# A change to a kernel

A Trainium2 kernel in raw Bass. Each change is traced through the code before it is run; then its result is given, and at the end why.

## The inputs

From the reference program:

~~~python
D_MODEL = 1024
BATCH = 1
SEQ = 256
DEPTH = 2
HEAD_DIM = 64
ROPE_THETA = 10000.0
A_Q_HEADS = 8
A_KV_HEADS = 2
A_WINDOW = 128
A_BLOCK = 128
B_Q_HEADS = 8
B_Q_RANK = 256
B_IDX_HEADS = 8
B_IDX_DIM = HEAD_DIM
B_TOPK_MAX = 256
B_QBLOCK = 128
C_HEADS = 16
C_BLOCK = 256
C_TOPK = 3
C_QCHUNK = 16
D_FF = 4 * D_MODEL
N_EVEN = (DEPTH + 1) // 2
N_ODD = DEPTH // 2
DN_ALPHA = (2 * DEPTH) ** 0.25
DN_BETA = (8 * DEPTH) ** -0.25
LN_EPS = 1e-5
RMS_EPS = 1e-6
AB_WIDTHS = (A_Q_HEADS * HEAD_DIM, A_KV_HEADS * HEAD_DIM, A_KV_HEADS * HEAD_DIM,
             B_Q_RANK, HEAD_DIM, HEAD_DIM, B_IDX_DIM, B_IDX_HEADS)
AB_IN_WIDTH = sum(AB_WIDTHS)
AB_MIX_WIDTH = (A_Q_HEADS + B_Q_HEADS) * HEAD_DIM
C_WIDTH = C_HEADS * HEAD_DIM
N_A_LAYERS = DEPTH // 2
N_B_LAYERS = DEPTH - N_A_LAYERS
HGRN_EXPAND = 128
HGRN_HEADS = D_MODEL // HGRN_EXPAND
HGRN_DK = HGRN_EXPAND
HGRN_DV = D_MODEL // HGRN_HEADS
HGRN_CHUNK = 64
MLA_HEADS = 16
MLA_NOPE = 128
MLA_ROPE = 64
MLA_V = 128
def setup_inputs(seed=0):
    out = dict(first_inputs(seed))
    for name, value in second_inputs(seed + 1).items():
        if name != "x":
            out[name + "_2"] = value
    return out
def setup_inputs(seed=0):
    import zlib
    import numpy as np
    out = dict(_drawn_inputs(seed))
    spreads = {}
    factors = {'ab_q_norm': 8.0,
     'ab_sinks': 6.295,
     'hgrn_norm_2': 3.351,
     'hgrn_g_norm_2': 4.693,
     'mla_norm_2': 8.0,
     'mla_q_norm_2': 8.0,
     'kv_in_norm_2': 8.0,
     'kv_norm_2': 8.0,
     'final_norm_2': 8.807,
     'mlp_norm_2': 4.258}
    for name, (base, spread) in spreads.items():
        noise = np.random.default_rng([zlib.crc32(name.encode()), seed]).standard_normal(out[name].shape)
        drawn = base * np.exp(spread * noise) if base else spread * noise
        out[name] = __import__('jax').numpy.asarray(drawn.astype(out[name].dtype))
    for name, factor in factors.items():
        out[name] = (out[name] * factor).astype(out[name].dtype)
    return out
~~~

## The kernel

This version passes the check below. Parts that the changes do not touch are left out, as marked.

~~~python
import math
import concourse.bass as bass
from concourse import mybir
from contextlib import ExitStack
D = 1024
SEQ = 256
P = 128
TT = SEQ // P
KT = D // P
HD = 64
D_FF = 4 * D
HEADS_A, KV_A, HEADS_B, HEADS_C = 8, 2, 8, 16
# ... lines 13 to 15 left out
MLA_HEADS, NOPE, ROPE = 16, 128, 64
# ... lines 17 to 39 left out
NCOLS = _at
BARE_LEVELS = (6, 7)
LEVELS = 8
N_CONST = 4 + LEVELS
# ... lines 44 to 55 left out
HTF = 0
ADAW = HTF + 2048
# ... lines 58 to 62 left out
def START_BUF(A, i):
    at = (ADAW, ADAW + D, SCR, SCR + D, SCR + 2 * D, SCR + 3 * D, SCR + 4 * D, SCR + 5 * D)[i % START_BUFS]
    return A[:, at:at + D]
def two_block_kernel(nc, stream, ada_w, ada_b, x, x_t, pos, cols, ln_g, ln_b, sinks, g_norm, final_norm,
# ... lines 67 to 72 left out
    with ctx:
        def sb(name, shape, dt=f32):
            return ctx.enter_context(nc.sbuf_tensor(name, shape, dt))
        def sem(name):
            return ctx.enter_context(nc.semaphore(name))
# ... lines 78 to 80 left out
        X = sb("X", [P, TT, D])
# ... lines 82 to 84 left out
        A = sb("A", [P, ARENA])
        ident = sb("ident", [P, P])
        perm = sb("perm", [P, P])
        ones = sb("ones", [P, P])
        ident_b = sb("ident_b", [P, P], bf16)
        causal_b = sb("causal_b", [P, P], bf16)
        band_b = sb("band_b", [P, P], bf16)
# ... lines 92 to 94 left out
        vec = sb("vec", [P, NCOLS])
        silu_c = sb("silu_c", [P, KT])
# ... lines 97 to 100 left out
        rc = sb("rc", [P, 2])
        sink_r = sb("sink_r", [P, HEADS_A])
        lb_c = sb("lb_c", [P, 2, KT])
# ... lines 104 to 111 left out
        B = [ctx.enter_context(nc.psum_tensor(f"bank{i}", [P, 512], f32)) for i in range(8)]
        def arena(at, *shape):
            n = 1
            for s in shape:
                n *= s
            v = A[:, at:at + n]
            if len(shape) == 2:
                v = v.rearrange("p (a b) -> p a b", a=shape[0])
            return v
        def two(v):
            return v.rearrange("p (a b) -> p a b", a=2)
        hTf = arena(HTF, KT, SEQ)
# ... lines 124 to 130 stand in the diff
        def ada_part(part):
            return arena(ADAW + D * part, D)
        def adas_before(s_, k=0, part=0):
            return (2 * KT + 3 * KT * (s_ - 1) if s_ else 0) + (3 if s_ else 2) * k + part
        N = arena(SCR, TT, D)
        rows = arena(SCR + 2048, 2, D)
        u_f = arena(SCR + 4096, 2, 512)
# ... lines 138 to 140 left out
        AB_QK = SCR
# ... lines 142 to 148 left out
        C_V, C_QK = SCR, SCR + 2048
# ... lines 150 to 155 left out
        L_QN, L_KN, L_QR, L_KR, L_V = 2048, 6144, 10240, 12288, 12544
# ... lines 157 to 162 left out
        m8, iw = arena(AB_MASK + 192, 2, 8), arena(AB_MASK + 208, TT, IDX_HEADS)
        gn_r = A[:, H_GN:H_GN + P]
        def tile_at(base, j):
            return A[:, base + 256 * j:base + 256 * (j + 1)]
        raw_full = [sem(f"raw_full{i}") for i in range(SLOTS)]
        ld_start = [sem(f"ld_start{i}") for i in range(START_BUFS)]
        (hi_done, lo_done, unit_done, fill_done, fill_read, u_ready, v_step, y_done, y_read, rstd_ready,
# ... lines 170 to 182 stand in the diff
         out_ready, stored) = map(sem, (
            "ix_ps", "ix_relu", "ix_used", "chosen", "e_done", "silu_done", "lb_in", "lb_exp", "lv_ps", "lv_used", "s01_done",
            "ho_ps", "ho_sq", "ho_read", "sq_done", "half_ready", "staged", "o_ready", "out_ready", "stored"))
        C_T = {"cq_ab": (R_lo[:, 4:6, :], R_lo[:, 6:8, :]), "cq": (hT_hi[:, 4:6, :], hT_lo[:, 4:6, :]),
               "ckv": (hT_hi[:, 6:8, :], hT_lo[:, 6:8, :])}
        def head(n):
            pp = A[:, HTF + 384 * (n % 2):][:, 0:384], A[:, HTF + 768 + 384 * (n % 2):][:, 0:384]
            if n < 8:
                kv = n // (HEADS_A // KV_A)
                return dict(qk=[(tile_at(AB_QK, n // 2), tile_at(AB_QK, 4 + kv), 64 * (n % 2), HD)],
                            v=[A[:, AB_TOK + 256 * t + 64 * kv:][:, 0:64] for t in range(TT)], dv=HD, mask="band",
                            scale=HD ** -0.5, sink=n, o=tile_at(AB_QK, n // 2), oc=64 * (n % 2), pp=pp,
                            units=(AB + 1, AB + 2, AB + 5 + n // 4))
            if n < 16:
                h = n - 8
                return dict(qk=[(tile_at(AB_QK, 8 + h // 2), tile_at(AB_QK, 6), 64 * (h % 2), HD)],
                            v=[A[:, AB_TOK + 256 * t + 128:][:, 0:64] for t in range(TT)], dv=HD, mask="chosen",
                            scale=HD ** -0.5, sink=None, o=tile_at(AB_QK, 8 + h // 2), oc=64 * (h % 2), pp=pp,
                            units=(AB + 1, AB + 3, AB + 4))
            if n < 32:
                h = n - 16
                q, k = 4 * (h // 4) + (h % 4) // 2, 4 * (h // 4) + 2 + (h % 4) // 2
                return dict(qk=[(tile_at(C_QK, q), tile_at(C_QK, k), 64 * (h % 2), HD)],
                            v=[A[:, C_V + D * t + 64 * h:][:, 0:64] for t in range(TT)], dv=HD, mask="causal",
                            scale=HD ** -0.5, sink=None, o=tile_at(C_QK, q), oc=64 * (h % 2), pp=pp,
                            units=(CU + h // 4, CU + 4 + 2 * (h // 4), CU + 5 + 2 * (h // 4)))
            h = n - 32
            return dict(qk=[(tile_at(L_QN, h), tile_at(L_KN, h), 0, NOPE),
                            (tile_at(L_QR, h // 2), tile_at(L_KR, 0), 64 * (h % 2), ROPE)],
                        v=[A[:, L_V + 2 * D * t + 128 * h:][:, 0:128] for t in range(TT)], dv=128, mask="causal",
                        scale=(NOPE + ROPE) ** -0.5, sink=None, o=tile_at(L_QN, h), oc=0, pp=pp,
# ... lines 214 to 231 left out
        def downs(u0, groups, after=None):
# ... lines 233 to 374 left out
        def _(sp):
            def load(u, s):
                sp.dma_start(raw[:, s, :], stream[u]).then_inc(raw_full[s], 16)
            def load_start(i):
                if i >= START_BUFS:
# ... lines 380 to 395 stand in the diff
            with sp.Fori(1, UNITS // SLOTS) as i:
                for s in range(SLOTS):
                    sp.wait_ge(lo_done, SLOTS * i + (s + 1 - SLOTS))
                    load(SLOTS * i + s, s)
            for u in range(UNITS // SLOTS * SLOTS, UNITS):
                sp.wait_ge(lo_done, u + 1 - SLOTS)
                load(u, u % SLOTS)
            for t in range(TT):
                sp.wait_ge(out_ready, t + 1)
                sp.dma_start(out[t * P:(t + 1) * P, :], N[:, t, :]).then_inc(stored, 16)
            sp.wait_ge(stored, 16 * TT)
        @block.gpsimd
        def _(pool):
            pool.wait_ge(ada_col, 1)
            pool.memset(ada_acc, 0.0).then_inc(pool_zero, 1)
        @block.tensor
        def _(pe):
# ... lines 413 to 430 left out
            def fill(u, part, parts, form, src, reader):
# ... lines 432 to 435 left out
                bank = B[b]
# ... lines 437 to 531 left out
            def qk(k):
                h, bank = head(k), B[4 + k % 2]
# ... lines 534 to 537 left out
                for t in range(TT):
# ... lines 539 to 545 left out
                    else:
                        if t == 1 and h["mask"] == "band":
                            pe.matmul(bank[:, 128:256], ident_b[:, :], band_b[:, :], start=False, stop=False,
                                      skip_group_check=True)
                        m = pe.matmul(bank[:, 256 * t:256 * t + P], ident_b[:, :], causal_b[:, :], start=False, stop=True,
                                      skip_group_check=True)
# ... lines 552 to 559 left out
            def pv(k):
# ... lines 561 to 567 left out
                pe.matmul(B[7][:, dv:2 * dv], pt[:, 2 * P:3 * P], h["v"][1], start=False, stop=True,
                          skip_group_check=True).then_inc(pv_done, 1)
            def mlp(m, u0):
# ... lines 571 to 594 left out
                pe.wait_ge(gate_read, n["gates"])
# ... lines 596 to 614 left out
            def gate(first=False):
                if n["y"]:
                    pe.wait_ge(y_read, n["y"] - 2)
                if first:
                    pe.wait_ge(gate_used, KT)
                acc = gate_r if first else ada_acc[:, 2 * D:3 * D]
                for h in range(2):
                    m = pe.matmul(B[4 + h][:, :], ones[:, :], acc[:, 512 * h:512 * h + 512], start=True, stop=True)
                m.then_inc(gate_ps, 1)
                n["gates"] += 1
            pe.wait_ge(consts_ready, 1)
            for step in STEPS:
                kind, a = step[0], step[1:]
                if kind == "start":
# ... lines 629 to 642 stand in the diff
                    fill(*a[0:6])
                elif kind == "rope":
                    pe.wait_ge(turn_f, n["turn"] + 1)
                    claim(2)
                    buf, w = a[0] + 512 * (n["turn"] % 2), a[3]
                    pe.matmul(B[2][:, 0:w], perm[:, :], A[:, buf:buf + w], start=True, stop=True).then_inc(turn_ps, 1)
                    n["turn"] += 1
                    held[2] = (roped, n["turn"])
                elif kind == "turn2":
                    n["c"] += 1
                    pe.wait_ge(o_ready, n["c"])
                    t2 = two(a[0])
# ... lines 655 to 659 left out
                elif kind == "index":
                    h = a[0]
                    if h == 0:
                        pe.wait_ge(*ready[(AB + 3, 0)])
                        pe.wait_ge(*ready[(AB + 4, 1)])
                        pe.wait_ge(gate_read, n["gates"])
# ... lines 666 to 674 left out
                elif kind == "head":
                    k, first, last = a
                    if k == first:
                        pe.wait_ge(gate_read, n["gates"])
# ... lines 679 to 697 left out
                elif kind in ("down", "last"):
                    u, g = a[0], a[1]
                    if kind == "down" and a[2]:
                        if n["y"]:
                            pe.wait_ge(y_read, n["y"])
                        pe.wait_ge(gate_read, n["gates"])
# ... lines 704 to 737 left out
                elif kind == "level":
                    l = a[0]
                    for g in range(2):
                        if l == 0:
                            pe.wait_ge(silu_done, 8)
# ... lines 743 to 746 left out
                        for h in range(4 * g, 4 * g + 4):
                            for t in range(TT):
# ... lines 749 to 751 left out
                                bank = B[6 + g] if l == LEVELS else B[4 + 2 * g + i // 4]
# ... lines 753 to 782 left out
        def _(act):
            n = dict(fill=0, rope=0, pair=0, rstd=0, e=0, x=0, part=0, gates=0)
            def hi(u, s, k):
# ... lines 786 to 788 left out
                act.activation(w_hi[:, s, :], raw[:, s, :], ACT.Copy).then_inc(hi_done, 1)
# ... lines 790 to 794 left out
            def turned(b, j, scale, bias):
# ... lines 796 to 798 left out
                for i in range(4):
                    k = 4 * (j % 2) + i
                    ins = act.activation(hTf[:, k, P * t:P * t + P], B[b][:, P * i:P * i + P], ACT.Identity,
                                         scale=scale[:, k:k + 1], bias=bias[:, k:k + 1])
                ins.then_inc(pair_f, 1)
            def normalise(t, rms):
# ... lines 805 to 808 left out
                act.activation(N[:, t, c], X[:, t, c], ACT.Identity, scale=rstd[:, t:t + 1], bias=bias).then_inc(n_ready, 1)
            def load_ada(s, k, part, i=0):
                act.wait_ge(ada_used, adas_before(s, k - 1, part + 1) if isinstance(i, int) else
                            3 * i + adas_before(s, k - 1, part + 1))
                src = ada_w[s, k + i] if isinstance(i, int) else ada_w[s, i + k]
                act.dma_start(ada_part(part), src[:, D * part:D * part + D]).then_inc(ld_adas[part], 16)
            def ada_begin(s):
# ... lines 816 to 822 stand in the diff
                    act.dma_start(ada_part(part), ada_w[s, 0, :, D * part:D * part + D]).then_inc(ld_adas[part], 16)
            def mlp(m, u0, s_ada):
                f0 = n["fill"]
                def relu(k, kp, u):
# ... lines 827 to 829 left out
                    act.activation(u_f[:, kp, :], B[(f0 + kp) % 2][:, :], ACT.Relu).then_inc(fill_read, 1)
# ... lines 831 to 845 left out
                for k in (PAIRS - 2, PAIRS - 1):
                    relu(k, k % 2, T_unit(u0, k))
                    ahead(T_unit(u0, k))
                    if k < PAIRS - 1:
                        ahead(D_unit(u0, k - 1))
                        if s_ada:
# ... lines 852 to 876 stand in the diff
                        ins.then_inc(pair_f, 1)
# ... lines 878 to 883 stand in the diff
                elif kind == "angles":
                    act.wait_ge(ang_ready, 1)
                    for i, dst in enumerate((sinT, cosT)):
                        ins = act.activation(dst[:, :], arena(ANGLES + SEQ * (2 + i), SEQ), ACT.Sin)
                    ins.then_inc(trig_done, 1)
                elif kind in ("gate", "gate0"):
                    act.wait_ge(gate_ps, n["gates"] + 1)
                    act.wait_ge(y_read, 4 * n["gates"]) if n["gates"] else None
                    for h in range(2):
                        ins = act.activation(gate_r[:, 512 * h:512 * h + 512], B[4 + h][:, :], ACT.Identity,
                                             bias=ones[:, 0:1])
                    ins.then_inc(gate_read, 1)
                    n["gates"] += 1
                    if n["gates"] == 1:
                        act.dma_start(X[:, :, :], x.rearrange("(t p) d -> p t d", p=P)).then_inc(ld_x, 16)
# ... lines 899 to 902 left out
                elif kind == "fill":
                    u, part, parts, form, src, reader, dst = a
# ... lines 905 to 909 left out
                    bank = B[n["fill"] % 2]
# ... lines 911 to 913 left out
                    if reader == "plain":
                        if len(dst.shape) == 3:
                            act.activation(dst, two(bank[:, :]), ACT.Copy).then_inc(fill_read, 1)
                        else:
                            act.activation(dst, bank[:, :], ACT.Copy).then_inc(fill_read, 1)
                    elif reader == "rope":
# ... lines 920 to 923 left out
                        act.activation(A[:, dst + 512 * (r % 2):][:, 0:w], bank[:, 0:w], ACT.Copy).then_inc(turn_f, 1)
                        n["rope"] += 1
                    else:
                        e = A[:, H_E + 512 * (n["e"] % 2):][:, 0:512]
# ... lines 928 to 937 stand in the diff
                        ahead(u)
                elif kind == "turn2":
                    n["pair"] += 1
                    act.wait_ge(pair_ready, n["pair"] - 1)
                    act.wait_ge(pair_turned, n["pair"] - 4)
                    for k in range(2):
                        ins = act.activation(cT_f[:, k, :], B[(n["fill"] + 1) % 2][:, 256 * k:256 * k + 256], ACT.Identity,
                                             scale=vec[:, a[1] + k:a[1] + k + 1], bias=zero8[:, 0:1])
# ... lines 946 to 960 left out
                elif kind == "head":
                    k, first, last = a
                    if k < last:
# ... lines 964 to 968 left out
                        h, bank = head(k), B[4 + k % 2]
# ... lines 970 to 975 left out
                        act.activation(pb[:, 128:384], bank[:, 128:384], ACT.Exp, bias=nb[:, k % 4, 1:2],
                                       scale=h["scale"], accum_out=sm[:, k % 4, 1:2]).then_inc(exp_done, 1)
                    if first <= k - 2 < last:
# ... lines 979 to 981 left out
                        act.activation(head(k - 2)["pp"][1], B[6][:, 0:384], ACT.Copy).then_inc(pt_done, 1)
                elif kind == "turn":
# ... lines 984 to 992 left out
                    act.activation(A[:, at:at + 512], B[j][:, :], ACT.Copy).then_inc(pair_f, 1)
                elif kind == "rows":
# ... lines 995 to 998 left out
                    act.dma_start(rows[:, 0, :], ln_g[layer, j].partition_broadcast(P)).then_inc(ld_row, 16)
                    act.dma_start(rows[:, 1, :], ln_b[layer, j].partition_broadcast(P)).then_inc(ld_row, 16)
                elif kind == "final_row":
                    act.wait_ge(pair_turned, n["pair"] - 4)
                    act.dma_start(rows[:, 0, :], final_norm.partition_broadcast(P)).then_inc(ld_fn, 16)
                elif kind == "down":
                    ahead(a[0])
                elif kind == "bound":
# ... lines 1007 to 1023 left out
                    for t in range(TT):
# ... lines 1025 to 1029 left out
                        if what != "final":
                            if t == 0 and b < 3:
                                act.wait_ge(col_ready, b + 2)
# ... lines 1033 to 1043 left out
                elif kind == "hg_start":
                    act.wait_ge(pair_ready, n["pair"])
                    act.dma_start(A[:, H_E:H_E + LEVELS * P], consts[:, 4 * P:]).then_inc(ld_level, 16)
                    act.dma_start(gn_r, g_norm.partition_broadcast(P)).then_inc(ld_gn, 16)
                    act.dma_start(cosT[:, :], rope_2[:, 0, :]).then_inc(ld_rope2, 16)
                    act.dma_start(sinT[:, :], rope_2[:, 1, :]).then_inc(ld_rope2, 16)
                    act.wait_ge(lb_in, 1)
                    act.activation(tmp_c[:, 2, :], tmp_c[:, 0, :], ACT.Exp)
                    act.activation(tmp_c[:, 3, :], tmp_c[:, 1, :], ACT.Exp).then_inc(lb_exp, 1)
                elif kind == "level" and a[0] == LEVELS:
                    for g in range(2):
                        act.wait_ge(lv_ps, 2 * LEVELS + g + 1)
                        act.activation(A[:, H_S01 + 512 * g:H_S01 + 512 * g + 512], B[6 + g][:, :],
                                       ACT.Copy).then_inc(s01_done, 1)
# ... lines 1058 to 1067 left out
                elif kind == "turn_tile":
                    t = a[0]
                    for j in range(2):
                        n["pair"] += 1
                        act.wait_ge(pair_turned, n["pair"] - 4)
                        act.activation(hTf[:, 4 * j:4 * j + 4, P * t:P * t + P],
                                       B[2 * t + j][:, :].rearrange("p (k s) -> p k s", k=4), ACT.Copy).then_inc(pair_f, 1)
        @block.vector
        def _(v):
            n = dict(step=0, plain=0, rope=0, pair=0, e=0, row=0, n=0, gates=0, x=0, y=0, sq=0, root=0, half=0, f=0, staged=0, u={})
            def link(ins):
                n["step"] += 1
                ins.then_inc(v_step, 1)
                v.wait_ge(v_step, n["step"])
# ... lines 1082 to 1127 left out
            def split_tile(t, hi, lo):
                for j in range(2):
                    c = slice(4 * j, 4 * j + 4)
                    split(hTf[:, c, P * t:P * t + P], hi[:, c, P * t:P * t + P], lo[:, c, P * t:P * t + P])
            def low(u, s):
                v.wait_ge(hi_done, u + 1)
                v.tensor_tensor(w_lo[:, s, :], raw[:, s, :], w_hi[:, s, :], ALU.subtract).then_inc(lo_done, 1)
            def ada(s, k, part):
# ... lines 1136 to 1151 stand in the diff
                def square(k, kp, step, u_free):
                    v.wait_ge(fill_read, k + (p0 + 1))
                    v.tensor_tensor(u_f[:, kp, :], u_f[:, kp, :], u_f[:, kp, :], ALU.mult).then_inc(v_step, 1)
                    v.wait_ge(v_step, step + 1)
                    if u_free is not None:
                        v.wait_ge(unit_done, u_free + 1)
                    v.tensor_copy(u_hi[kp], two(u_f[:, kp, :])).then_inc(v_step, 1)
                    v.wait_ge(v_step, step + 2)
                    v.tensor_tensor(u_lo[kp], two(u_f[:, kp, :]), u_hi[kp], ALU.subtract).then_inc(u_ready, 1)
                def low_ahead(u, i=0):
                    low(4 * i + (u + SLOTS), u % SLOTS)
                square(0, 0, st, None)
                square(1, 1, st + 2, None)
                if s_ada:
                    zero_acc()
                    v.wait_ge(ld_bias, 16 * (s_ada + 1))
                for u in range(u0, u0 + 3):
                    low_ahead(u)
                with v.Fori(0, LOOPS) as i:
                    for j in range(2):
                        square(2 * i + (2 + j), j, 4 * i + (st + 4 + 2 * j), 4 * i + D_unit(u0, j))
                        low_ahead(T_unit(u0, 2 + j), i)
                        if s_ada and j == 0:
                            for part in range(3):
                                c = slice(D * part, D * part + D)
                                v.wait_ge(ld_adas[part], 16 * i + 16 * (KT * (s_ada - 1) + 1))
                                v.wait_ge(ada_used, 3 * i + adas_before(s_ada))
                                v.scalar_tensor_tensor(out=ada_acc[:, c], in0=ada_part(part),
                                                       scalar=silu_c[:, bass.ds(i, 1)], in1=ada_acc[:, c],
                                                       op0=ALU.mult, op1=ALU.add).then_inc(ada_used, 1)
# ... lines 1182 to 1189 left out
                    if T_unit(u0, k) + SLOTS < UNITS:
                        low_ahead(T_unit(u0, k))
                    if k < PAIRS - 1 and D_unit(u0, k - 1) + SLOTS < UNITS:
                        low_ahead(D_unit(u0, k - 1))
# ... lines 1194 to 1202 stand in the diff
            link(v.tensor_tensor(silu_c[:, :], tmp_c[:, 1, :], vec[:, 0:KT], ALU.mult))
# ... lines 1204 to 1217 stand in the diff
                link(v.tensor_copy(cs, ang.bitcast(mybir.dt.int32)))
                link(v.tensor_scalar(ang, cs, rc[:, 0:1], None, ALU.mult))
                for i, quarter in enumerate((0.0, 0.25)):
                    r = arena(ANGLES + SEQ * (2 + i), SEQ)
                    link(v.tensor_scalar(cs, ang, 1.0 / TWO_PI, quarter, ALU.mult, ALU.add))
                    link(v.tensor_scalar(cs, cs, ROUNDER, None, ALU.add))
                    link(v.tensor_scalar(cs, cs, ROUNDER, None, ALU.subtract))
                    link(v.tensor_copy(r, ang))
                    for part in TWO_PI_PARTS:
                        link(v.scalar_tensor_tensor(out=r, in0=cs, scalar=-part, in1=r, op0=ALU.mult, op1=ALU.add))
                    if quarter:
                        link(v.tensor_scalar(r, r, TWO_PI / 4, None, ALU.add))
                    link(v.tensor_scalar(r, r, PI_BELOW, -PI_BELOW, ALU.min, ALU.max))
                r = arena(ANGLES + 2 * SEQ, SEQ)
                v.tensor_scalar(r, r, rc[:, 1:2], None, ALU.mult).then_inc(ang_ready, 1)
            def finish(s):
                v.wait_ge(ada_col, s + 1)
                shift, sc1 = B[3][:, 0:KT], B[3][:, KT:2 * KT]
                if s == 0:
                    link(v.tensor_scalar(sc_c[:, :], sc1, 1.0, None, ALU.add))
                    v.tensor_copy(bi_c[:, :], shift).then_inc(col_ready, 1)
                else:
                    g = vec[:, COL["ln_g"] + KT * (s - 1):COL["ln_g"] + KT * s]
                    b = vec[:, COL["ln_b"] + KT * (s - 1):COL["ln_b"] + KT * s]
                    link(v.tensor_scalar(tmp_c[:, 0, :], sc1, 1.0, None, ALU.add))
                    link(v.tensor_tensor(sc_c[:, :], tmp_c[:, 0, :], g, ALU.mult))
                    link(v.tensor_tensor(tmp_c[:, 1, :], tmp_c[:, 0, :], b, ALU.mult))
                    v.tensor_tensor(bi_c[:, :], tmp_c[:, 1, :], shift, ALU.add).then_inc(col_ready, 1)
            for step in STEPS:
                kind, a = step[0], step[1:]
# ... lines 1248 to 1256 stand in the diff
                    angles()
                elif kind == "gate_sum":
                    v.wait_ge(ld_gate, 16 * (len(gate_bufs) + 1))
                    for i, k in enumerate(a[1:]):
                        v.scalar_tensor_tensor(out=gate_r, in0=gate_w[k], scalar=silu_c[:, k:k + 1], in1=gate_r,
                                               op0=ALU.mult, op1=ALU.add).then_inc(gate_used, 1)
                        v.wait_ge(gate_used, a[0] + i + 1)
                elif kind in ("gate", "gate0"):
                    n["gates"] += 1
                    v.wait_ge(gate_ps, n["gates"])
                    if n["gates"] == 3:
                        zero_acc()
                elif kind == "fill":
                    u, part, parts, form, src, reader, dst = a
                    n["plain"] += reader == "plain"
                    if reader == "plain":
                        n["u"][u] = n["plain"]
                    if reader in ("silu", "forget", "gate"):
                        i = n["e"]
# ... lines 1276 to 1287 stand in the diff
                            gb = gn_r.unsqueeze(1).unsqueeze(1).to_broadcast([P, TT, 2, P])
                            v.tensor_tensor(g4, g4, gb, ALU.mult).then_inc(silu_done, 1)
                        else:
                            f, k = A[:, H_F + 512 * dst:][:, 0:512], A[:, H_K + 512 * dst:][:, 0:512]
                            for q in range(2):
                                c, m = slice(256 * q, 256 * q + 256), 2 * dst + q
                                (link if q else mark)(v.tensor_scalar(
                                    f[:, c], e[:, c], lb_c[:, 1, m:m + 1], lb_c[:, 0, m:m + 1], ALU.mult, ALU.add))
                            v.tensor_scalar(k, f, -1.0, 1.0, ALU.mult, ALU.add).then_inc(silu_done, 1)
                elif kind == "rope":
                    tmp, turned_at, dst, w = a
                    r = n["rope"]
                    n["rope"] += 1
                    v.wait_ge(turn_f, r + 1)
                    v.wait_ge(trig_done, 1)
                    if w == 256:
                        v.wait_ge(ld_rope2, 32)
# ... lines 1305 to 1315 left out
                    v.tensor_tensor(d, d, tb, ALU.add).then_inc(roped, 1)
# ... lines 1317 to 1371 left out
                elif kind == "head":
                    k, first, last = a
                    if k < last:
                        v.wait_ge(s_done, k + 1)
                        h, bank = head(k), B[4 + k % 2]
# ... lines 1377 to 1379 left out
                            link(v.tensor_scalar(mx[:, k % 4, :], mx[:, k % 4, :], h["scale"], None, ALU.mult))
# ... lines 1381 to 1384 left out
                            v.tensor_scalar(nb[:, k % 4, :], mx[:, k % 4, :], -h["scale"], None,
                                            ALU.mult).then_inc(max_done, 1)
# ... lines 1387 to 1401 left out
                elif kind == "bound":
# ... lines 1403 to 1431 left out
                    def stage():
# ... lines 1433 to 1442 left out
                        v.tensor_tensor(hT_lo[:, c, q], hTf[:, c, q], hT_hi[:, c, q], ALU.subtract).then_inc(pair_ready, 1)
                        c = slice(4, 8)
                        split(hTf[:, c, q], hT_hi[:, c, q], hT_lo[:, c, q])
                    def affine(t):
                        if t == 0:
                            n["row"] += 1
                            v.wait_ge(ld_row, 32 * n["row"])
                        link(v.tensor_tensor(X[:, t, :], N[:, t, :], rows[:, 0, :], ALU.mult))
                        v.tensor_tensor(X[:, t, :], X[:, t, :], rows[:, 1, :], ALU.add).then_inc(x_ready, 1)
# ... lines 1452 to 1494 left out
                    if what == "final":
                        v.wait_ge(half_ready, n["half"])
                        v.wait_ge(ld_fn, 16)
# ... lines 1498 to 1509 left out
                    if what != "final":
                        for u in (last_unit + SLOTS - 1, last_unit + SLOTS):
                            low(u, u % SLOTS)
                elif kind == "mlp":
                    mlp(a[0], a[1], a[2])
                elif kind == "hg_start":
                    v.wait_ge(ld_level, 16)
                    link(v.tensor_copy(level_m[:, :, :], arena(H_E, LEVELS, P)))
                    l0, l1 = vec[:, COL["lb"]:COL["lb"] + KT], vec[:, COL["lb"] + KT:COL["lb"] + 2 * KT]
                    link(v.tensor_tensor(tmp_c[:, 2, :], l0, l1, ALU.max))
                    link(v.tensor_tensor(tmp_c[:, 0, :], l0, tmp_c[:, 2, :], ALU.subtract))
                    v.tensor_tensor(tmp_c[:, 1, :], l1, tmp_c[:, 2, :], ALU.subtract).then_inc(lb_in, 1)
                    v.wait_ge(lb_exp, 1)
# ... lines 1523 to 1529 stand in the diff
                        link(v.memset(A[:, H_ST:H_ST + 2048], 0.0))
                    if l == LEVELS:
                        continue
                    W = 4 * SEQ
                    for g in range(2):
# ... lines 1535 to 1537 left out
                        for i in range(2):
                            st = A[:, H_ST + 1024 * g + 512 * i:][:, 0:512].rearrange("p (a b) -> p a b", b=P)
                            ps = B[4 + 2 * g + i][:, :].rearrange("p (a b) -> p a b", b=P)
# ... lines 1541 to 1576 left out
def kernel(**inputs):
# ... lines 1578 to 1620 left out
    cols = np.concatenate([columns(g[k]) for k in (
# ... lines 1622 to 1624 left out
    consts = [i == j, (i // 64 == j // 64) & ((i % 64 + 32) % 64 == j % 64)]
    consts = [m.astype(np.float32) for m in consts]
# ... lines 1627 to 1631 left out
    consts = np.stack(consts, axis=1).reshape(P, N_CONST * P)
# ... lines 1633 to 1662 left out
~~~

## The check

Each version is built for the chip and then run in the instruction-level simulator with its race detector on. The run must end, and the outputs must be finite and agree with the reference within bounds. A version can fail by a data race, a semaphore race, a deadlock, NaN or inf, wrong values, a read of memory that it has not written, or a refusal by the build. The simulator fills memory that was never written with NaN and refuses most reads of bytes that still belong to an earlier tile. The race detector takes semaphore waits and drains, with what follows from them, as order. Queue order serves between TensorE's matmuls and transposes, except in the row-tile case below; on another engine it does not order a compute instruction's write after an earlier compute instruction's read, whatever the distance. It also counts as data races, when nothing orders them, two engines on one PSUM bank and 32-partition quadrant, reads included; two matmuls from different row tiles of one tiling mode into one bank and quadrant; and two Pool instructions in which different Q7 cores both read or both write the same 16 partitions, the cores being counted from each operand's start partition. A wait on an engine's compute instruction covers its earlier compute instructions. Most reads of SBUF or PSUM bytes last written under another tensor's name are refused, padding included.

## Change 1, to the kernel above

~~~diff
--- before.py
+++ after.py
@@ -124,7 +124,8 @@
         cT_f = arena(HTF + 1024, 2, SEQ)
         ada_acc, gate_r = arena(ADAC, 3 * D), arena(GATE, D)
         ANGLES = SCR + 6 * D
-        START_CONSTS = HTF + 3 * 512
+        START_CONSTS = ADAW + 2 * D
+        start_bias = X[0:1, :, :].rearrange("p t d -> p (t d)")
         gate_bufs = [((0, 2), X[:, :, :].rearrange("p t d -> p (t d)")), ((2, 5), arena(ADAW, 3 * D)),
                      ((5, 7), arena(SCR + 2 * D, 2 * D)), ((7, 8), arena(HTF, D))]
         gate_w = [buf[:, D * i:D * i + D] for (k0, k1), buf in gate_bufs for i in range(k1 - k0)]
@@ -170,13 +171,14 @@
          n_ready, pair_turned, pair_f, pair_ready, x_ready) = map(sem, (
             "hi_done", "lo_done", "unit_done", "fill_done", "fill_read", "u_ready", "v_step", "y_done", "y_read",
             "rstd_ready", "n_ready", "pair_turned", "pair_f", "pair_ready", "x_ready"))
+        ld_xt = [sem(f"ld_xt{i}") for i in range(2)]
         ld_adas = [sem(f"ld_ada{i}") for i in range(3)]
-        (ld_const, ld_row, ld_gate, ld_level, ld_bias, ld_sink, ld_vec, ld_pos, ld_x, ld_xt, ld_gn, ld_rope2, ld_fn) = map(sem, (
-            "ld_const", "ld_row", "ld_gate", "ld_level", "ld_bias", "ld_sink", "ld_vec", "ld_pos", "ld_x", "ld_xt", "ld_gn", "ld_rope2",
+        (ld_const, ld_row, ld_gate, ld_level, ld_bias, ld_sink, ld_vec, ld_pos, ld_x, ld_gn, ld_rope2, ld_fn) = map(sem, (
+            "ld_const", "ld_row", "ld_gate", "ld_level", "ld_bias", "ld_sink", "ld_vec", "ld_pos", "ld_x", "ld_gn", "ld_rope2",
             "ld_fn"))
-        (consts_ready, c_exp, ang_ready, trig_done, ada_used, gate_used, acc_zero, pool_zero, ada_col, col_ready, gate_ps, gate_read, turn_f,
+        (consts_ready, bias_col, c_exp, ang_ready, trig_done, ada_used, gate_used, acc_zero, pool_zero, ada_col, col_ready, gate_ps, gate_read, turn_f,
          turn_ps, roped, s_done, max_done, exp_done, t_done, pt_done, pv_done, o_done) = map(sem, (
-            "consts_ready", "c_exp", "ang_ready", "trig_done", "ada_used", "gate_used", "acc_zero", "pool_zero", "ada_col", "col_ready", "gate_ps",
+            "consts_ready", "bias_col", "c_exp", "ang_ready", "trig_done", "ada_used", "gate_used", "acc_zero", "pool_zero", "ada_col", "col_ready", "gate_ps",
             "gate_read", "turn_f", "turn_ps", "roped", "s_done", "max_done", "exp_done", "t_done", "pt_done", "pv_done",
             "o_done"))
         (ix_ps, ix_relu, ix_used, chosen, e_done, silu_done, lb_in, lb_exp, lv_ps, lv_used, s01_done, ho_ps, ho_sq, ho_read, sq_done, half_ready, staged, o_ready,
@@ -380,16 +382,20 @@
                     sp.wait_ge(ada_used, i - START_BUFS + 1)
                 part, k = i // KT, i % KT
                 sp.dma_start(START_BUF(A, i), ada_w[0, k, :, D * part:D * part + D]).then_inc(ld_start[i % START_BUFS], 16)
+            sp.dma_start(vec[:, :], cols).then_inc(ld_vec, 16)
             for i in range(2 * KT):
-                if i == 2 * KT - 3:
-                    load(0, 0)
                 load_start(i)
-            sp.wait_ge(consts_ready, 1)
-            sp.dma_start(hTf, x_t.rearrange("(k p) t -> p k t", p=P)).then_inc(ld_xt, 16)
+            load(0, 0)
+            for j in range(2):
+                sp.dma_start(hTf[:, 4 * j:4 * j + 4, :], x_t[512 * j:512 * j + 512, :].rearrange("(k p) t -> p k t", p=P)).then_inc(
+                    ld_xt[j], 16)
+            sp.dma_start(A[:, START_CONSTS:START_CONSTS + 4 * P], consts[:, 0:4 * P]).then_inc(ld_const, 16)
             load(1, 1)
             load(2, 2)
             sp.wait_ge(ada_used, adas_before(0, KT))
             load(3, 3)
+            sp.wait_ge(bias_col, 1)
+            sp.wait_ge(consts_ready, 2)
             for (k0, k1), buf in gate_bufs[:-1]:
                 sp.dma_start(buf.rearrange("p (k n) -> p k n", n=D),
                              ada_w[0, k0:k1, :, 2 * D:3 * D].rearrange("k p n -> p k n")).then_inc(ld_gate, 16)
@@ -629,14 +635,23 @@
                     n["pair"] = made["h"] = 4
                 elif kind == "finish":
                     claim(3)
+                    if a[0] == 0:
+                        pe.wait_ge(ld_bias, 16)
+                        for j in range(2 * KT):
+                            m = pe.matmul(B[3][:, j:j + 1], start_bias[:, P * j:P * j + P], ones[0:1, 0:1], start=j == 0,
+                                          stop=False, skip_group_check=True)
+                        m.then_inc(bias_col, 1)
                     for j in range(2 * KT):
-                        if j == 0 and a[0] == 0:
-                            pe.wait_ge(ada_used, KT)
-                        elif j == (0 if a[0] else KT):
+                        if a[0] == 0 and j % KT == 0:
+                            pe.wait_ge(ada_used, j + KT)
+                        elif j == 0:
                             pe.wait_ge(ada_used, adas_before(a[0], KT))
-                        m = pe.matmul(B[3][:, j:j + 1], ada_acc[:, P * j:P * j + P], ones[:, 0:1], start=True, stop=True)
+                        m = pe.matmul(B[3][:, j:j + 1], ada_acc[:, P * j:P * j + P], ones[:, 0:1], start=a[0] > 0,
+                                      stop=True, skip_group_check=True)
                     m.then_inc(ada_col, 1)
                     held[3] = (col_ready, a[0] + 1)
+                    if a[0] == 0:
+                        pe.wait_ge(consts_ready, 2)
                 elif kind == "gate0" or kind == "gate" and a[0] == 2:
                     gate(kind == "gate0")
                 elif kind == "fill":
@@ -816,7 +831,7 @@
                 if s == 1:
                     act.wait_ge(pool_zero, 1)
                 else:
-                    act.wait_ge(acc_zero, s + 1)
+                    act.wait_ge(acc_zero, s)
                 act.dma_start(ada_acc[0:1, :], ada_b[s:s + 1, :]).then_inc(ld_bias, 16)
                 for part in range(3):
                     act.wait_ge(ada_used, adas_before(s))
@@ -852,25 +867,19 @@
                             for part in range(3):
                                 load_ada(s_ada, KT - 1, part)
                 n["fill"] += PAIRS
-            act.dma_start(vec[:, :], cols).then_inc(ld_vec, 16)
-            act.dma_start(A[:, START_CONSTS:START_CONSTS + 4 * P], consts[:, 0:4 * P]).then_inc(ld_const, 16)
-            act.dma_start(rc[:, :], rope_cols).then_inc(ld_pos, 16)
-            act.dma_start(A[:, ANGLES:ANGLES + SEQ].bitcast(mybir.dt.int32), pos.partition_broadcast(P)).then_inc(ld_pos, 16)
-            act.dma_start(sink_r[:, :], sinks.partition_broadcast(P)).then_inc(ld_sink, 16)
+            act.dma_start(start_bias, ada_b[0:1, 0:2 * D]).then_inc(ld_bias, 16)
             act.wait_ge(ld_vec, 16)
             act.activation(silu_c[:, :], vec[:, 0:KT], ACT.Exp, scale=-1.0).then_inc(c_exp, 1)
-            act.wait_ge(acc_zero, 1)
-            act.dma_start(ada_acc[0:1, 0:2 * D], ada_b[0:1, 0:2 * D]).then_inc(ld_bias, 16)
-            act.wait_ge(acc_zero, 2)
-            act.dma_start(gate_r[0:1, :], ada_b[0:1, 2 * D:3 * D]).then_inc(ld_gate, 16)
-            act.wait_ge(ld_sink, 16)
+            act.dma_start(rc[:, :], rope_cols).then_inc(ld_pos, 16)
+            act.dma_start(sink_r[:, :], sinks.partition_broadcast(P)).then_inc(ld_sink, 16)
+            act.dma_start(A[:, ANGLES:ANGLES + SEQ].bitcast(mybir.dt.int32), pos.partition_broadcast(P)).then_inc(ld_pos, 16)
             hi(0, 0, 1)
             for step in STEPS:
                 kind, a = step[0], step[1:]
                 if kind == "finish" and a[0] == 0:
-                    act.wait_ge(ld_xt, 16)
                     act.wait_ge(col_ready, 1)
                     for j in range(4):
+                        act.wait_ge(ld_xt[j // 2], 16)
                         for k in (2 * j, 2 * j + 1):
                             ins = act.activation(hTf[:, k, :], hTf[:, k, :], ACT.Identity, scale=sc_c[:, k:k + 1],
                                                  bias=bi_c[:, k:k + 1])
@@ -878,6 +887,9 @@
                     n["pair"] = 4
                     for u in range(1, SLOTS):
                         hi(u, u, 1)
+                    act.wait_ge(acc_zero, 1)
+                    act.dma_start(gate_r[0:1, :], ada_b[0:1, 2 * D:3 * D]).then_inc(ld_gate, 16)
+                    act.wait_ge(ld_sink, 16)
                     act.wait_ge(pair_ready, 4)
                     (k0, _), buf = gate_bufs[-1]
                     act.dma_start(buf, ada_w[0, k0, :, 2 * D:3 * D]).then_inc(ld_gate, 16)
@@ -928,10 +940,10 @@
                         if n["e"] >= 2:
                             act.wait_ge(silu_done, n["e"] - 1)
                         if reader == "silu":
-                            act.activation(dst, bank[:, :], ACT.Copy)
+                            act.activation(dst, bank[:, :], ACT.Copy, scale=0.5)
                         elif reader == "gate":
-                            act.activation(dst, two(bank[:, :]), ACT.Copy)
-                        act.activation(e, bank[:, :], ACT.Exp, scale=-1.0).then_inc(e_done, 1)
+                            act.activation(dst, two(bank[:, :]), ACT.Copy, scale=0.5)
+                        act.activation(e, bank[:, :], ACT.Tanh, scale=0.5).then_inc(e_done, 1)
                         n["e"] += 1
                     n["fill"] += 1
                     if part == parts - 1:
@@ -1136,16 +1148,20 @@
                 c = slice(D * part, D * part + D)
                 if s == 0:
                     v.wait_ge(ld_start[k], 16 * (part + 1))
-                if s:
-                    v.wait_ge(ld_adas[part], 16 * (KT * (s - 1) + k + 1))
+                    if k:
+                        v.wait_ge(ada_used, KT * part + k)
+                        v.scalar_tensor_tensor(out=ada_acc[:, c], in0=START_BUF(A, k), scalar=silu_c[:, k:k + 1],
+                                               in1=ada_acc[:, c], op0=ALU.mult, op1=ALU.add).then_inc(ada_used, 1)
+                    else:
+                        v.tensor_scalar(ada_acc[:, c], START_BUF(A, k), silu_c[:, k:k + 1], None,
+                                        ALU.mult).then_inc(ada_used, 1)
+                    return
+                v.wait_ge(ld_adas[part], 16 * (KT * (s - 1) + k + 1))
                 if k == 0:
                     v.wait_ge(ld_bias, 16 * (s + 1))
-                elif s:
+                else:
                     v.wait_ge(ada_used, adas_before(s, k - 1, part + 1))
-                else:
-                    v.wait_ge(ada_used, KT * part + k)
-                w = ada_part(part) if s else START_BUF(A, k)
-                v.scalar_tensor_tensor(out=ada_acc[:, c], in0=w, scalar=silu_c[:, k:k + 1], in1=ada_acc[:, c],
+                v.scalar_tensor_tensor(out=ada_acc[:, c], in0=ada_part(part), scalar=silu_c[:, k:k + 1], in1=ada_acc[:, c],
                                        op0=ALU.mult, op1=ALU.add).then_inc(ada_used, 1)
             def mlp(m, u0, s_ada):
                 p0, st = n["plain"], n["step"]
@@ -1194,9 +1210,8 @@
                 n["step"], n["plain"] = st, p0 + PAIRS
             def zero_acc():
                 v.memset(ada_acc, 0.0).then_inc(acc_zero, 1)
-            v.memset(ada_acc[:, 0:2 * D], 0.0).then_inc(acc_zero, 1)
             v.memset(zero8[:, :], 0.0)
-            link(v.memset(ones[:, :], 1.0))
+            v.memset(ones[:, :], 1.0).then_inc(consts_ready, 1)
             v.wait_ge(c_exp, 1)
             link(v.tensor_scalar(tmp_c[:, 0, :], silu_c[:, :], 1.0, None, ALU.add))
             link(v.reciprocal(tmp_c[:, 1, :], tmp_c[:, 0, :]))
@@ -1204,14 +1219,6 @@
             for part in range(2):
                 for k in range(KT):
                     ada(0, k, part)
-                if part == 0:
-                    v.wait_ge(ld_const, 16)
-                    cst = arena(START_CONSTS, 4, P)
-                    for i, dst in ((0, ident), (1, perm), (0, ident_b), (2, causal_b), (3, band_b)):
-                        ins = v.tensor_copy(dst[:, :], cst[:, i, :])
-                    ins.then_inc(consts_ready, 1)
-                    v.memset(gate_r, 0.0).then_inc(acc_zero, 1)
-            low(0, 0)
             def angles():
                 ang, cs = arena(ANGLES, SEQ), arena(ANGLES + SEQ, SEQ)
                 v.wait_ge(ld_pos, 32)
@@ -1248,9 +1255,16 @@
                 if kind == "finish":
                     if a[0] == 0:
                         finish(0)
+                        low(0, 0)
                         for j in range(4):
                             c = slice(2 * j, 2 * j + 2)
                             split(hTf[:, c, :], hT_hi[:, c, :], hT_lo[:, c, :])
+                        v.memset(gate_r, 0.0).then_inc(acc_zero, 1)
+                        v.wait_ge(ld_const, 16)
+                        cst = arena(START_CONSTS, 4, P)
+                        for i, dst in ((0, ident), (1, perm), (0, ident_b), (2, causal_b), (3, band_b)):
+                            ins = v.tensor_copy(dst[:, :], cst[:, i, :])
+                        ins.then_inc(consts_ready, 1)
                 elif kind == "rest":
                     low(a[0], a[0] % SLOTS)
                 elif kind == "angles":
@@ -1276,12 +1290,12 @@
                         e = A[:, H_E + 512 * (i % 2):][:, 0:512]
                         n["e"] += 1
                         v.wait_ge(e_done, n["e"])
-                        link(v.tensor_scalar(e, e, 1.0, None, ALU.add))
-                        link(v.reciprocal(e, e))
                         if reader == "silu":
-                            v.tensor_tensor(dst, dst, e, ALU.mult).then_inc(silu_done, 1)
+                            v.scalar_tensor_tensor(out=dst, in0=e, scalar=1.0, in1=dst, op0=ALU.add,
+                                                   op1=ALU.mult).then_inc(silu_done, 1)
                         elif reader == "gate":
-                            link(v.tensor_tensor(dst, dst, two(e), ALU.mult))
+                            link(v.scalar_tensor_tensor(out=dst, in0=two(e), scalar=1.0, in1=dst, op0=ALU.add,
+                                                        op1=ALU.mult))
                             if i == 8:
                                 v.wait_ge(ld_gn, 16)
                             g4 = dst.rearrange("p t (h v) -> p t h v", v=P)
@@ -1523,7 +1537,8 @@
                     link(v.tensor_tensor(tmp_c[:, 0, :], tmp_c[:, 2, :], tmp_c[:, 3, :], ALU.add))
                     link(v.reciprocal(tmp_c[:, 1, :], tmp_c[:, 0, :]))
                     link(v.tensor_tensor(lb_c[:, 0, :], tmp_c[:, 2, :], tmp_c[:, 1, :], ALU.mult))
-                    link(v.tensor_scalar(lb_c[:, 1, :], lb_c[:, 0, :], -1.0, 1.0, ALU.mult, ALU.add))
+                    link(v.tensor_scalar(lb_c[:, 1, :], lb_c[:, 0, :], -0.5, 0.5, ALU.mult, ALU.add))
+                    link(v.tensor_scalar(lb_c[:, 0, :], lb_c[:, 0, :], 0.5, 0.5, ALU.mult, ALU.add))
                 elif kind == "level":
                     l = a[0]
                     if l == 0:
~~~

### Trace

1. The hunks, in order.
   - START_CONSTS moves to ADAW+2D. `start_bias` is a view of X partition 0, and ld_xt becomes two semaphores.
   - New semaphore bias_col.
   - sp now issues vec, 16 start loads, load(0,0), two halves of hTf, and consts, then waits for bias_col and consts_ready 2 before the gate loads.
   - PE finish: sixteen K=1 bias matmuls into B[3], after which the ada matmuls accumulate.
   - ada_begin's acc_zero count drops by one.
   - act prologue: the start bias goes to X, and the small DMAs are reordered.
   - act finish: ld_xt waits per half. The gate_r bias and ld_sink wait are moved here.
   - act and vector readers: Tanh replaces Exp.
   - vector `ada`: the first product is a tensor_scalar. The prologue memset of ada_acc is dropped, and the gate_r memset, consts copies and low(0,0) move.
   - lb_c becomes halved coefficients.

2. START_CONSTS and X. Who else writes ADAW+2D..+512 early? START_BUF uses ADAW, ADAW+D and SCR..SCR+6D. The constant SCR is left out, but ada_part and gate_bufs treat ADAW..ADAW+3D as one 3D block. The next writer is gate buffer (2,5), and sp first does `sp.wait_ge(consts_ready, 2)`, which the last ident/perm/mask copy raises. X is next written by gate buffer (0,2), after `sp.wait_ge(bias_col, 1)`, raised by the last bias matmul. Both reuses are closed.

3. hTf is now loaded without a wait. The old wait protected the consts staged at HTF+1536, which are no longer there. No START_BUF lies in HTF. hTf is 8×256=2048 columns, and ADAW=HTF+2048. Halves: j=0 fills k 0..3, j=1 fills k 4..7. act trips: j=0 touches k 0,1 under ld_xt[0]; j=1 k 2,3 under ld_xt[0]; j=2 k 4,5 under ld_xt[1]; j=3 k 6,7 under ld_xt[1]. All match. The gate buffer (7,8) at HTF is still behind pair_ready 4.

4. sp start loads. Trip i=8 waits ada_used≥1, and i=15 waits ≥8. Vector part 0, k=0..7 raises ada_used to 8 needing only c_exp and ld_start. c_exp needs ld_vec, and vec is the first DMA on sp. Nothing there needs consts or hTf, so no cycle arises.

5. Vector `ada(0,k,part)`. For k=0, tensor_scalar writes ada_acc[:, c] outright, so no zeroing is needed. For k=3, part 1 it waits ada_used≥11, which covers all earlier products. silu_c is ready through `link`. Columns 2D:3D stay unwritten until the Pool memset of the whole ada_acc, after ada_col 1. PE's finish 0 reads only 16×128=2048 columns.

6. Bias in PSUM. Does the start flag leave columns accumulating onto stale data? Bias j=0 has start=True, which by the Trainium skill's PSUM page clears the written bits of bank 3 over the output's quadrants, here all four. Bias j=1..15 has start=False onto clear bits, so it overwrites and sets its column. The ada matmuls have start=False onto set bits, so they add. None of them has start=True for a[0]=0, so no bias is lost. Each s>0 column is complete with one matmul under start=True, as before.

7. Operands of the bias matmul: start_bias[0:1, 128j..] has K=1, M=128, fp32; ones[0:1,0:1] is the moving operand; the output is [128,1]. Row positions: all sixteen start at partition 0 (row tile 0), and the following full-array matmuls also start at row 0. These are not two different row tiles of one mode. `pe.wait_ge(consts_ready, 1)` now covers the ones memset, and `pe.wait_ge(ld_bias, 16)` covers the bias row. The constants ident and perm come under the new `consts_ready, 2` wait at the end of finish 0, before any fill.

8. ada matmul waits: j=0 waits 0+8=8, and j=8 waits 8+8=16, which are the products of the two parts. Correct.

9. Deadlock over the moved work. Vector runs finish(0), which needs ada_col 1, then raises col_ready. low(0,0) needs hi_done 1, which act does before STEPS after raw_full[0]; load(0,0) is issued after the start loads. act then makes hTf and pair_f, and does hi(1..3); raw 3 needs only ada_used 16. Vector splits, zeroes gate_r (acc_zero 1), and waits ld_const, which sp issued long before. act then passes acc_zero 1 and sends the gate_r bias. sp's consts_ready 2 follows from vector and nothing vector awaits there depends on it. PE waits for the same value. No cycle.

10. Counters. acc_zero: previously two prologue raises, now one; ada_begin asks s instead of s+1, so s=2 asks 2, met by the zero_acc after gate_r's. ld_bias still has one DMA for s=0, so 16*(s+1) holds; the second is issued after pool_zero, hence after ada_col and PE's wait. ld_gate: three sp buffers, one act buffer and one bias give 80 = 16*(4+1). consts_ready rises twice, both on vector.

11. The removed `link(v.memset(ones))` and the unlinked zero8 memset: does any engine read them unordered? PE is covered by consts_ready 1. The printed act use of ones is after gate_ps, and of zero8 in turn2; both follow col_ready, a later Vector increment. `link` counts through n["step"], so fewer links keep v_step consistent.

12. sink_r and rc. `angles` waits ld_pos 32, both DMAs. The ld_sink wait is still on act before the attention heads, with later act increments carrying it to vector.

13. Tanh values. silu: dst=0.5x, e=tanh(x/2), and (e+1)·0.5x = x·sigmoid(x). Forget: f = lb+(1−lb)·0.5(1+t) = (0.5−0.5lb)t + (0.5+0.5lb). lb_c[1] is formed first from the old lb_c[0] and linked, then lb_c[0] is rewritten in place and linked. f takes lb_c[1] as multiplier and lb_c[0] as addend, as wanted. k=1−f is unchanged. The loss in 1+t for very negative x is about 1e-7 absolute, harmless here.

14. Order in those readers. act writes dst, then e with e_done; the wait covers the earlier dst write. The gate branch has in0=two(e) and dst both [P,2,256], linked before the gn multiply. In forget, the two f halves are marked and linked before k; the body of `mark` is left out. Copy with an immediate scale fits the ScalarE page's func(scale·in+bias), and that page puts tanh beside exp in one set.

15. Weighing. Reuses, counts and algebra close. The riskiest new access is the bias accumulation in bank 3; it closes through `start=j==0` together with `start=a[0] > 0`. The next is the X reuse, closed by the bias_col wait. Remaining doubt lies in left-out lines, such as SCR and `split`. The forecast is a pass.

Verdict before the run: it passes the check (chance of passing: 85 in 100).

### Result

The version passed the check. It also gave the right result on a Trainium2 chip.

## Why change 1 passed

A near version failed with a semaphore race:

~~~text
SemaphoreRace: Activation (I-6536) waits for semaphore $139 ld_xt >= 16, which can be met by SP (I-78) (incremented it to 16) and also by SP (I-79) (incremented it to 32): on hardware the wait may pass after either.
~~~

From that version to this one:

~~~diff
--- before.py
+++ after.py
@@ -172,7 +172,8 @@
             "hi_done", "lo_done", "unit_done", "fill_done", "fill_read", "u_ready", "v_step", "y_done", "y_read",
             "rstd_ready", "n_ready", "pair_turned", "pair_f", "pair_ready", "x_ready"))
+        ld_xt = [sem(f"ld_xt{i}") for i in range(2)]
         ld_adas = [sem(f"ld_ada{i}") for i in range(3)]
-        (ld_const, ld_row, ld_gate, ld_level, ld_bias, ld_sink, ld_vec, ld_pos, ld_x, ld_xt, ld_gn, ld_rope2, ld_fn) = map(sem, (
-            "ld_const", "ld_row", "ld_gate", "ld_level", "ld_bias", "ld_sink", "ld_vec", "ld_pos", "ld_x", "ld_xt", "ld_gn", "ld_rope2",
+        (ld_const, ld_row, ld_gate, ld_level, ld_bias, ld_sink, ld_vec, ld_pos, ld_x, ld_gn, ld_rope2, ld_fn) = map(sem, (
+            "ld_const", "ld_row", "ld_gate", "ld_level", "ld_bias", "ld_sink", "ld_vec", "ld_pos", "ld_x", "ld_gn", "ld_rope2",
             "ld_fn"))
         (consts_ready, bias_col, c_exp, ang_ready, trig_done, ada_used, gate_used, acc_zero, pool_zero, ada_col, col_ready, gate_ps, gate_read, turn_f,
@@ -388,5 +389,5 @@
             for j in range(2):
                 sp.dma_start(hTf[:, 4 * j:4 * j + 4, :], x_t[512 * j:512 * j + 512, :].rearrange("(k p) t -> p k t", p=P)).then_inc(
-                    ld_xt, 16)
+                    ld_xt[j], 16)
             sp.dma_start(A[:, START_CONSTS:START_CONSTS + 4 * P], consts[:, 0:4 * P]).then_inc(ld_const, 16)
             load(1, 1)
@@ -879,5 +880,5 @@
                     act.wait_ge(col_ready, 1)
                     for j in range(4):
-                        act.wait_ge(ld_xt, 16 * (j // 2 + 1))
+                        act.wait_ge(ld_xt[j // 2], 16)
                         for k in (2 * j, 2 * j + 1):
                             ins = act.activation(hTf[:, k, :], hTf[:, k, :], ACT.Identity, scale=sc_c[:, k:k + 1],
~~~

The easiest place to break is the split load of `hTf`. SP issues two DMAs back to back with no wait between them, one for k 0..3 and one for k 4..7, and Activation starts on the first half before it asks for the second. `ld_xt = [sem(f"ld_xt{i}") for i in range(2)]` gives each DMA its own semaphore, and `act.wait_ge(ld_xt[j // 2], 16)` asks for the full 16 of exactly the half that trip j reads: j=0,1 the first, j=2,3 the second.

The near version raised one `ld_xt` from both DMAs and waited for `16 * (j // 2 + 1)`. The message names the wait for 16 and the two SP increments, I-78 and I-79, that can each meet it. The Trainium skill's DMA page gives the reason: DMAs in flight together have no completion order, and engine completions of a later one can fill the count of an earlier one, so 16 does not mean that the first half landed.

The other reuses hold by printed lines: X by `sp.wait_ge(bias_col, 1)`, the constants' staging area by `sp.wait_ge(consts_ready, 2)`, and the bias in bank 3 by `start=j == 0` with `start=a[0] > 0`.

The trace in hindsight. The forecast was right. Step 3 decided the place where the near version broke: its trips j=0..3 recount correctly to semaphores 0, 0, 1, 1, though it did not say why one shared semaphore would fail. Step 6 settled the bank 3 accumulation, and the run and chip result agree with it. Step 10's "s=2 asks 2, met by the zero_acc after gate_r's" recounts: `act.wait_ge(acc_zero, s)` asks for 2, the `gate_r` memset in finish 0 raises `acc_zero` once and a `zero_acc` raises it again; that the second raise is the `zero_acc` meant for s=2 rests on left-out STEPS. Steps 2 and 14 rested on left-out SCR and `mark`; the pass settles both doubts for the simulator.

To carry over. When one DMA is split into several that are in flight together and a reader starts on the first part early, check that each part raises its own semaphore and that every wait names the part it reads; a count short of the total on a shared semaphore does not identify which DMA landed.
